# Normalise, transpose and modulate hand-off: half-row signalling of xhat and a different engine split for the first hT_hi chunk

A Trainium2 kernel in raw Bass, reviewed for correctness before it was run.

## The reference

~~~python
import jax, jax.numpy as jnp
from jax import lax
import numpy as np
D_MODEL = 1024
BATCH = 1
SEQ = 256
DEPTH = 2
N_MIXERS = 3
Q_BLOCK = 128
ROPE_THETA = 500000.0
EPS = 1e-6
MAX_POS_OFFSET = 4096
SB_HEADS = 8
SB_HEAD_DIM = D_MODEL // SB_HEADS
MLA_HEADS = 8
MLA_Q_LORA = 256
MLA_KV_LORA = 128
MLA_NOPE_DIM = 128
MLA_ROPE_DIM = 64
MLA_V_DIM = D_MODEL // MLA_HEADS
DSA_HEADS = 8
DSA_KV_HEADS = 2
DSA_HEAD_DIM = 128
DSA_ROT_DIM = DSA_HEAD_DIM // 4
IDX_HEADS = 8
IDX_DIM = 64
IDX_ROT_DIM = IDX_DIM // 4
DSA_TOPK_MAX = 256
DSA_IN_WIDTH = (DSA_HEADS * DSA_HEAD_DIM + 2 * DSA_KV_HEADS * DSA_HEAD_DIM
                + IDX_HEADS * IDX_DIM + IDX_DIM + IDX_HEADS)
D_FF = 2816
N_EXPERTS = 8
TOP_K = 2
D_FF_EXPERT = 1408
kernel_name = 'hybrid_sb_mla_dsa_moe_adaln'
def _n_layers_of(period, phase):
    return len(range(phase, DEPTH, period))
def _rmsnorm(x, g):
    xf = x.astype(jnp.float32)
    y = xf * lax.rsqrt(jnp.mean(xf * xf, axis=-1, keepdims=True) + EPS)
    return (y * g.astype(jnp.float32)).astype(x.dtype)
def _rope_tables(positions, rot_dim):
    inv_freq = ROPE_THETA ** (-jnp.arange(0, rot_dim, 2, dtype=jnp.float32) / rot_dim)
    ang = positions.astype(jnp.float32)[..., None] * inv_freq
    return jnp.cos(ang), jnp.sin(ang)
def _apply_rope(x, cos, sin):
    rot = 2 * cos.shape[-1]
    if x.ndim == 4:
        cos, sin = cos[:, :, None, :], sin[:, :, None, :]
    xr = x[..., :rot].astype(jnp.float32)
    x1, x2 = xr[..., :rot // 2], xr[..., rot // 2:]
    xr = jnp.concatenate([x1 * cos - x2 * sin, x2 * cos + x1 * sin], axis=-1).astype(x.dtype)
    return jnp.concatenate([xr, x[..., rot:]], axis=-1)
def _swiglu(h, w_gu, w_down):
    a, b = jnp.split(h @ w_gu, 2, axis=-1)
    return (jax.nn.silu(a) * b) @ w_down
def _stick_breaking(h, w_in, w_out):
    B, S, _ = h.shape
    q, k, v = jnp.split((h @ w_in).reshape(B, S, 3 * SB_HEADS, SB_HEAD_DIM), 3, axis=2)
    scale = SB_HEAD_DIM ** -0.5
    outs = []
    for start in range(0, S, Q_BLOCK):
        end = start + Q_BLOCK
        z = jnp.einsum('bqhd,bkhd->bhqk', q[:, start:end], k[:, :end]).astype(jnp.float32) * scale
        mask = jnp.arange(end)[None, :] < jnp.arange(start, end)[:, None]
        log_beta = jax.nn.log_sigmoid(z)
        log_fail = jnp.where(mask, jax.nn.log_sigmoid(-z), 0.0)
        tail = lax.cumsum(log_fail, axis=3, reverse=True) - log_fail
        a = jnp.where(mask, jnp.exp(log_beta + tail), 0.0)
        outs.append(jnp.einsum('bhqk,bkhd->bqhd', a.astype(v.dtype), v[:, :end]))
    o = jnp.concatenate(outs, axis=1).reshape(B, S, SB_HEADS * SB_HEAD_DIM)
    return o @ w_out
def _causal_softmax_attention(q, k, v, scale):
    S = q.shape[1]
    outs = []
    for start in range(0, S, Q_BLOCK):
        end = start + Q_BLOCK
        s = jnp.einsum('bqhd,bkhd->bhqk', q[:, start:end], k[:, :end]).astype(jnp.float32) * scale
        mask = jnp.arange(end)[None, :] <= jnp.arange(start, end)[:, None]
        p = jax.nn.softmax(jnp.where(mask, s, -jnp.inf), axis=-1)
        outs.append(jnp.einsum('bhqk,bkhd->bqhd', p.astype(v.dtype), v[:, :end]))
    return jnp.concatenate(outs, axis=1)
def _mla(h, cos, sin, w_in, g_q, w_q_up, g_kv, w_kv_up, w_out):
    B, S, _ = h.shape
    c_q, c_kv, k_rope = jnp.split(h @ w_in, [MLA_Q_LORA, MLA_Q_LORA + MLA_KV_LORA], axis=-1)
    q = (_rmsnorm(c_q, g_q) @ w_q_up).reshape(B, S, MLA_HEADS, MLA_NOPE_DIM + MLA_ROPE_DIM)
    q_nope, q_rope = jnp.split(q, [MLA_NOPE_DIM], axis=-1)
    kv = (_rmsnorm(c_kv, g_kv) @ w_kv_up).reshape(B, S, MLA_HEADS, MLA_NOPE_DIM + MLA_V_DIM)
    k_nope, v = jnp.split(kv, [MLA_NOPE_DIM], axis=-1)
    q_rope = _apply_rope(q_rope, cos, sin)
    k_rope = _apply_rope(k_rope, cos, sin)
    q = jnp.concatenate([q_nope, q_rope], axis=-1)
    k = jnp.concatenate([k_nope, jnp.broadcast_to(k_rope[:, :, None, :], (B, S, MLA_HEADS, MLA_ROPE_DIM))], axis=-1)
    o = _causal_softmax_attention(q, k, v, (MLA_NOPE_DIM + MLA_ROPE_DIM) ** -0.5)
    return o.reshape(B, S, MLA_HEADS * MLA_V_DIM) @ w_out
def _dsa(h, cos_a, sin_a, cos_i, sin_i, w_in, g_kidx, w_out):
    B, S, _ = h.shape
    widths = [DSA_HEADS * DSA_HEAD_DIM, DSA_KV_HEADS * DSA_HEAD_DIM, DSA_KV_HEADS * DSA_HEAD_DIM,
              IDX_HEADS * IDX_DIM, IDX_DIM]
    cuts = [int(i) for i in np.cumsum(widths)]
    q, k, v, q_idx, k_idx, w_idx = jnp.split(h @ w_in, cuts, axis=-1)
    q = _apply_rope(q.reshape(B, S, DSA_HEADS, DSA_HEAD_DIM), cos_a, sin_a)
    k = _apply_rope(k.reshape(B, S, DSA_KV_HEADS, DSA_HEAD_DIM), cos_a, sin_a)
    v = v.reshape(B, S, DSA_KV_HEADS, DSA_HEAD_DIM)
    q_idx = _apply_rope(q_idx.reshape(B, S, IDX_HEADS, IDX_DIM), cos_i, sin_i)
    k_idx = _apply_rope(_rmsnorm(k_idx, g_kidx), cos_i, sin_i)
    w_idx = w_idx.astype(jnp.float32) * (IDX_HEADS ** -0.5)
    n_sel = min(DSA_TOPK_MAX, S // 4)
    group = DSA_HEADS // DSA_KV_HEADS
    gather = jax.vmap(lambda t, i: t[i])
    outs = []
    for start in range(0, S, Q_BLOCK):
        end = start + Q_BLOCK
        n_keys = min(S, max(end, n_sel))
        q_pos = jnp.arange(start, end)
        logits = jnp.einsum('bqhd,bkd->bqhk', q_idx[:, start:end], k_idx[:, :n_keys]).astype(jnp.float32) * IDX_DIM ** -0.5
        score = jnp.einsum('bqhk,bqh->bqk', jax.nn.relu(logits), w_idx[:, start:end])
        score = jnp.where(jnp.arange(n_keys)[None, None, :] <= q_pos[None, :, None], score, -jnp.inf)
        _, sel = lax.top_k(score, n_sel)
        valid = sel <= q_pos[None, :, None]
        k_sel = gather(k, sel)
        v_sel = gather(v, sel)
        qg = q[:, start:end].reshape(B, Q_BLOCK, DSA_KV_HEADS, group, DSA_HEAD_DIM)
        s = jnp.einsum('bqgnd,bqkgd->bqgnk', qg, k_sel).astype(jnp.float32) * DSA_HEAD_DIM ** -0.5
        p = jax.nn.softmax(jnp.where(valid[:, :, None, None, :], s, -jnp.inf), axis=-1)
        o = jnp.einsum('bqgnk,bqkgd->bqgnd', p.astype(v.dtype), v_sel)
        outs.append(o.reshape(B, Q_BLOCK, DSA_HEADS * DSA_HEAD_DIM))
    return jnp.concatenate(outs, axis=1) @ w_out
def _moe(h, w_router, b_router, w_gu, w_down):
    logits = (h @ w_router).astype(jnp.float32) + b_router.astype(jnp.float32)
    top_vals, top_idx = lax.top_k(logits, TOP_K)
    top_w = jax.nn.softmax(top_vals, axis=-1)
    gates = jnp.sum(jax.nn.one_hot(top_idx, N_EXPERTS, dtype=jnp.float32) * top_w[..., None], axis=-2)
    out = jnp.zeros_like(h)
    for e in range(N_EXPERTS):
        out = out + gates[..., e:e + 1].astype(h.dtype) * _swiglu(h, w_gu[e], w_down[e])
    return out
def setup_inputs(seed: int = 0) -> dict:
    key = jax.random.key(seed)
    keys = iter(jax.random.split(key, 40))
    def nrm(shape, scale):
        return jax.random.normal(next(keys), shape, jnp.float32) * scale
    def gain(shape):
        return 1.0 + nrm(shape, 0.02)
    d = D_MODEL
    n_a, n_b, n_c = _n_layers_of(N_MIXERS, 0), _n_layers_of(N_MIXERS, 1), _n_layers_of(N_MIXERS, 2)
    n_dense, n_moe = _n_layers_of(2, 0), _n_layers_of(2, 1)
    x = nrm((BATCH, SEQ, d), 1.0)
    c = nrm((BATCH, d), 1.0)
    offset = jax.random.randint(next(keys), (BATCH, 1), 0, MAX_POS_OFFSET, dtype=jnp.int32)
    positions = offset + jnp.arange(SEQ, dtype=jnp.int32)[None, :]
    return {
        'x': x,
        'c': c,
        'positions': positions,
        'ada_w': nrm((DEPTH, d, 6 * d), 0.5 * d ** -0.5),
        'ada_b': nrm((DEPTH, 6 * d), 0.02),
        'norm_g': gain((DEPTH, 4, d)),
        'sb_w_in': nrm((n_a, d, 3 * SB_HEADS * SB_HEAD_DIM), d ** -0.5),
        'sb_w_out': nrm((n_a, SB_HEADS * SB_HEAD_DIM, d), (SB_HEADS * SB_HEAD_DIM) ** -0.5),
        'mla_w_in': nrm((n_b, d, MLA_Q_LORA + MLA_KV_LORA + MLA_ROPE_DIM), d ** -0.5),
        'mla_g_q': gain((n_b, MLA_Q_LORA)),
        'mla_w_q_up': nrm((n_b, MLA_Q_LORA, MLA_HEADS * (MLA_NOPE_DIM + MLA_ROPE_DIM)), MLA_Q_LORA ** -0.5),
        'mla_g_kv': gain((n_b, MLA_KV_LORA)),
        'mla_w_kv_up': nrm((n_b, MLA_KV_LORA, MLA_HEADS * (MLA_NOPE_DIM + MLA_V_DIM)), MLA_KV_LORA ** -0.5),
        'mla_w_out': nrm((n_b, MLA_HEADS * MLA_V_DIM, d), (MLA_HEADS * MLA_V_DIM) ** -0.5),
        'dsa_w_in': nrm((n_c, d, DSA_IN_WIDTH), d ** -0.5),
        'dsa_g_kidx': gain((n_c, IDX_DIM)),
        'dsa_w_out': nrm((n_c, DSA_HEADS * DSA_HEAD_DIM, d), (DSA_HEADS * DSA_HEAD_DIM) ** -0.5),
        'ffn_w_gu': nrm((n_dense, d, 2 * D_FF), d ** -0.5),
        'ffn_w_down': nrm((n_dense, D_FF, d), D_FF ** -0.5),
        'moe_w_router': nrm((n_moe, d, N_EXPERTS), d ** -0.5),
        'moe_b_router': nrm((n_moe, N_EXPERTS), 0.01),
        'moe_w_gu': nrm((n_moe, N_EXPERTS, d, 2 * D_FF_EXPERT), d ** -0.5),
        'moe_w_down': nrm((n_moe, N_EXPERTS, D_FF_EXPERT, d), D_FF_EXPERT ** -0.5),
    }
def reference(x, c, positions, ada_w, ada_b, norm_g, sb_w_in, sb_w_out, mla_w_in, mla_g_q,
              mla_w_q_up, mla_g_kv, mla_w_kv_up, mla_w_out, dsa_w_in, dsa_g_kidx, dsa_w_out,
              ffn_w_gu, ffn_w_down, moe_w_router, moe_b_router, moe_w_gu, moe_w_down):
    cond = jax.nn.silu(c)
    cos_m, sin_m = _rope_tables(positions, MLA_ROPE_DIM)
    cos_a, sin_a = _rope_tables(positions, DSA_ROT_DIM)
    cos_i, sin_i = _rope_tables(positions, IDX_ROT_DIM)
    counters = [0, 0, 0]
    for layer in range(DEPTH):
        mod = (cond @ ada_w[layer] + ada_b[layer])[:, None, :]
        sh_m, sc_m, g_m, sh_f, sc_f, g_f = jnp.split(mod, 6, axis=-1)
        gn = norm_g[layer]
        h = _rmsnorm(x, gn[0]) * (1.0 + sc_m) + sh_m
        kind = layer % N_MIXERS
        j = counters[kind]
        counters[kind] += 1
        if kind == 0:
            y = _stick_breaking(h, sb_w_in[j], sb_w_out[j])
        elif kind == 1:
            y = _mla(h, cos_m, sin_m, mla_w_in[j], mla_g_q[j], mla_w_q_up[j], mla_g_kv[j],
                     mla_w_kv_up[j], mla_w_out[j])
        else:
            y = _dsa(h, cos_a, sin_a, cos_i, sin_i, dsa_w_in[j], dsa_g_kidx[j], dsa_w_out[j])
        x = x + g_m * _rmsnorm(y, gn[1])
        h = _rmsnorm(x, gn[2]) * (1.0 + sc_f) + sh_f
        f = layer // 2
        if layer % 2 == 0:
            y = _swiglu(h, ffn_w_gu[f], ffn_w_down[f])
        else:
            y = _moe(h, moe_w_router[f], moe_b_router[f], moe_w_gu[f], moe_w_down[f])
        x = x + g_f * _rmsnorm(y, gn[3])
    return x
_drawn_inputs = setup_inputs
def setup_inputs(seed=0):
    import zlib
    import numpy as np
    out = dict(_drawn_inputs(seed))
    spreads = {}
    factors = {'mla_g_q': 5.632, 'mla_g_kv': 3.383, 'moe_b_router': 3.139}
    for name, (base, spread) in spreads.items():
        noise = np.random.default_rng([zlib.crc32(name.encode()), seed]).standard_normal(out[name].shape)
        drawn = base * np.exp(spread * noise) if base else spread * noise
        out[name] = __import__('jax').numpy.asarray(drawn.astype(out[name].dtype))
    for name, factor in factors.items():
        out[name] = (out[name] * factor).astype(out[name].dtype)
    return out
~~~

## The kernel before

This version passed the check below.

Parts that the change does not touch are left out, as marked.

~~~python
from contextlib import ExitStack
import concourse.bass as bass
from concourse import mybir
F32 = mybir.dt.float32
F32R = mybir.dt.float32r
I32 = mybir.dt.int32
ALU = mybir.AluOpType
ACT = mybir.ActivationFunctionType
AX = mybir.AxisListType
P = 128
T = 256
TC = T // P
D = 1024
DC = D // P
EPS = 1e-6
SB_H = 8
FF = 2816
FG = FF // 256
FC = FF // P
MLA_H = 8
QL, KVL, NOPE, ROPE = 256, 128, 128, 64
HR = ROPE // 2
MLA_IN = QL + KVL + ROPE
QW = NOPE + ROPE
KVW = 2 * P
E = 8
EF = 1408
EFC = EF // P
EW = (4, 4, 3)
EG = len(EW)
ED = (EFC + 1) // 2
VISITS = 2 * E
LW = 96
CAP = P
R = 6
PIECE = 2048
FAR = 2.0 ** 100
MAGIC = 12582912.0
TWO_PI = 6.283185307179586
PI_A, PI_B = 6.28125, 0.0019350051879882812
PI_C = TWO_PI - PI_A - PI_B
PI_MAX = 3.1415925
QKV_ORDER = ((0, 0), (1, 0), (2, 0), (0, 1), (1, 1), (2, 1), (3, 0), (3, 1), (4, 0), (4, 1), (5, 0), (5, 1))
QK_DONE = tuple(QKV_ORDER.index((g, 1)) + 1 for g in range(4))
COND_ROW = 20
NROWS = 21
def trunk(nc, x_d, c_d, pos_d, ada_w, ada_b, norm_g, sb_w_in, sb_w_out, mla_w_in, mla_g_q, mla_w_q_up,
# ... lines 48 to 99 left out
    NG = 4 * EG
    NK = NG + ED
    assert NK % R == 0 and NK % 3 == 0
    gw = [n * P for n in EW]
    f0 = [sum(EW[:j]) for j in range(EG)]
# ... lines 105 to 119 left out
    with ctx:
# ... lines 121 to 130 left out
        xhat_at = cursor[0]
        xhat = sb("xhat", [P, TC, D])
        hT_at = cursor[0]
        hT_hi = sb("hT_hi", [P, DC, T], F32R)
        hT_lo = sb("hT_lo", [P, DC, T], F32R)
        gate = [sb(f"gate{w}", [P, D]) for w in range(2)]
# ... lines 137 to 152 left out
        ssq = sb("ssq", [P, 8, TC])
        rstd = sb("rstd", [P, 8, TC])
        warm_out = sb("warm_out", [1, 16])
        ident_r = sb("ident_r", [P, P], F32R)
# ... lines 157 to 194 left out
        base = cursor[0]
        t32 = sb("t32", [P, DC, T], at=base + 36864)
        junk = sb("junk", [P, D], at=base)
        ang = sb("ang", [P, 2, TC, HR], at=base + 4096)
# ... lines 199 to 253 left out
        NB = 3
        m_hi = w_hi + [sb("m_hi2", [P, PIECE], F32R, at=acc_at + 8192)]
        m_lo = w_lo + [sb("m_lo2", [P, PIECE], F32R, at=acc_at + 16384)]
        x_rows = nc.dram_tensor("x_rows", [(VISITS + 1) * P, D], F32, kind="Internal").ap()
        y_rows = nc.dram_tensor("y_rows", [(VISITS + 1) * P, D], F32, kind="Internal").ap()
        assert base + 45056 <= nc.sbuf_usable_end, (base, nc.sbuf_usable_end)
        ps = ctx.enter_context(nc.psum_tensor("ps", [P, 8, 512], F32))
        def sem(name):
            return ctx.enter_context(nc.semaphore(name))
        landed = [sem(f"landed{r}") for r in range(R)]
        s_x, s_rows, s_small, s_out = sem("s_x"), sem("s_rows"), sem("s_small"), sem("s_out")
        freed = sem("freed")
        hi_done = sem("hi_done")
        used = sem("used")
        consts, idn, turn_ok = sem("consts"), sem("idn"), sem("turn_ok")
        s_lat = sem("s_lat")
        c0_done = sem("c0_done")
        freqT, freq_ok = sem("freqT"), sem("freq_ok")
        rowsT = sem("rowsT")
        cols_ok = sem("cols_ok")
        gated_0 = sem("gated_0")
        y6_ok, out_half = sem("y6_ok"), sem("out_half")
        sqa_done, base_ok, gated_ok = sem("sqa_done"), sem("base_ok"), sem("gated_ok")
        cond_ok, ada_half, x47_ok, acc_ok = sem("cond_ok"), sem("ada_half"), sem("x47_ok"), sem("acc_ok")
        mod_mm, mod_ok = sem("mod_mm"), sem("mod_ok")
        gate_mm, gate_ok, bias_in = sem("gate_mm"), sem("gate_ok"), sem("bias_in")
        s_gain = [sem(f"s_gain{w}") for w in range(2)]
        ss_done, root_done, eps_ok = sem("ss_done"), sem("root_done"), sem("eps_ok")
        rstd_done = sem("rstd_done")
        x_done = sem("x_done")
        xhat_done = sem("xhat_done")
        tr_done = sem("tr_done")
        t_done, t_act, hThi, hTlo = sem("t_done"), sem("t_act"), sem("hThi"), sem("hTlo")
        kr_read, qr_read, e_x01, macc_a = sem("kr_read"), sem("qr_read"), sem("e_x01"), sem("macc_a")
        ev_qkv, v_c0 = sem("ev_qkv"), sem("v_c0")
        z_mm, ln_ok, sp_ok, sphi, splo = sem("z_mm"), sem("ln_ok"), sem("sp_ok"), sem("sphi"), sem("splo")
        tail_mm, a_ok, pv_mm, ev_v, unseen_ok = (sem("tail_mm"), sem("a_ok"), sem("pv_mm"), sem("ev_v"),
                                                 sem("unseen_ok"))
        oT_hi, oT_lo = sem("oT_hi"), sem("oT_lo")
        sil_ok, hid_ok = sem("sil_ok"), sem("hid_ok")
        gThi, gTlo = sem("gThi"), sem("gTlo")
        trig_a, trig_ok = sem("trig_a"), sem("trig_ok")
        trig_mm, trigT_ok = sem("trig_mm"), sem("trigT_ok")
        lat_q, cT_ok, cThi, cTlo, sq_ok = sem("lat_q"), sem("cT_ok"), sem("cThi"), sem("cTlo"), sem("sq_ok")
        kt_ok, swr_ok = sem("kt_ok"), sem("swr_ok")
        sum_mm, root_kv_ok, qs_ok = sem("sum_mm"), sem("root_kv_ok"), sem("qs_ok")
        kra_ok, kr_mm, kr_ok = sem("kra_ok"), sem("kr_mm"), sem("kr_ok")
        qr_up, qra_ok, qr_mm, qr_ok = sem("qr_up"), sem("qra_ok"), sem("qr_mm"), sem("qr_ok")
        q_up_mm, qT_ok, k_up_mm, kT_a, kT_d = sem("q_up_mm"), sem("qT_ok"), sem("k_up_mm"), sem("kT_a"), sem("kT_d")
        v_mm, v_a, v_d, pad_ok = sem("v_mm"), sem("v_a"), sem("v_d"), sem("pad_ok")
        s_mm, smax_ok, exp_ok, prob_ok, pT_mm, pT_d, pT_a = (sem("s_mm"), sem("smax_ok"), sem("exp_ok"), sem("prob_ok"),
                                                             sem("pT_mm"), sem("pT_d"), sem("pT_a"))
        xr_mm, xr_a, xr_d, bias_mm, bias_ok, mod_r = (sem("xr_mm"), sem("xr_a"), sem("xr_d"), sem("bias_mm"),
                                                      sem("bias_ok"), sem("mod_r"))
        lg_mm, wt_a, wt_ok, member_ok, pos_mm, visit_ok = (sem("lg_mm"), sem("wt_a"), sem("wt_ok"),
                                                           sem("member_ok"), sem("pos_mm"), sem("visit_ok"))
        row_ok, s_rows_x, s_xe, comb_ok = sem("row_ok"), sem("s_rows_x"), sem("s_xe"), sem("comb_ok")
        s_blank = sem("s_blank")
        sel0_ok = sem("sel0_ok")
        sel_ok, sel_mm, selT_ok = sem("sel_ok"), sem("sel_mm"), sem("selT_ok")
        ylhi, yllo, yl_mm = sem("ylhi"), sem("yllo"), sem("yl_mm")
# ... lines 315 to 326 left out
        mod_no = {part: n + 1 for n, part in enumerate(((0, 0), (0, 1), (0, 2), (0, 3), (1, 0), (1, 1), (3, 0), (2, 0), (2, 1), (3, 1)))}
        t_before = (0, 4, 7)
        h_before = (0, 8, 14)
        def wait_piece(eng, n):
# ... lines 331 to 339 left out
        def paired_piece(n, third, q):
            if third == 2:
                seg = 4 + q // 4
                return ring[n % R][:, :].rearrange("p (k n) -> p k n", k=2), acc[:, seg * D:(seg + 1) * D]
            half = slice(512 * (q // 4), 512 * (q // 4) + 512)
            return (ring[n % R][:, :].rearrange("p (k s n) -> p k s n", k=2, s=2),
                    acc[:, 0:2 * D].rearrange("p (s n) -> p s n", s=2)[:, :, half])
        def chain(eng, step_sem):
            count = [0]
# ... lines 349 to 387 left out
        def _(pool):
# ... lines 389 to 425 left out
            for n in range(2):
                half = slice(ROPE * (1 - n), ROPE * (2 - n))
                pool.memset(krT[half, n, :], 0.0).then_inc(pad_ok, 1)
                pool.wait_ge(pad_ok, n + 1)
            pool.iota(slot_no[:, :], pattern=[[1, P]], base=0, channel_multiplier=0,
                      allow_small_or_imprecise_dtypes=True).then_inc(consts, 1)
            pool.wait_ge(s_blank, 32)
            pool.wait_ge(xhat_done, TC * 4)
            pool.wait_ge(row_ok, 1)
            for r in range(2):
                for c in range(TC):
                    n = TC * r + c
                    pool.indirect_dma_start(x_rows, bass.IndirectOffsetOnAxis(ap=row_in[:, n:n + 1], axis=0),
                                            xhat[:, c, :], None).then_inc(s_rows_x, 16)
            pool.wait_ge(s_rows_x, 16 * 2 * TC)
            pool.wait_ge(visit_ok, 1)
# ... lines 442 to 459 left out
            pool.wait_ge(comb_ok, 1)
            pool.tensor_tensor(xhat[:, 0, :], macc[:, 0, :], gate[1][:, :], ALU.mult).then_inc(gated_0, 1)
        @block.scalar
        def _(act):
# ... lines 464 to 484 left out
            def root(u, c, width=D):
                act.wait_ge(ss_done, TC * u + c + 1)
                act.activation(rstd[:, u, c:c + 1], ssq[:, u, c:c + 1], ACT.Sqrt, scale=1.0 / width,
                               bias=eps[:, 0:1]).then_inc(root_done, 1)
            def branch_squares(u, q, b0, m, out=junk, halves=range(TC)):
                for c in range(TC):
                    if c == 0:
# ... lines 492 to 495 left out
                    root(q, c)
                for c in halves:
                    act.wait_ge(x_done, TC * x_norm[u] + c + 1)
                    squares(u, c, x[:, c, :], out)
# ... lines 500 to 511 left out
            def late_squares(i, q, b0, m, out):
                act.wait_ge(base_ok, i + 1)
                for c in range(TC):
# ... lines 515 to 521 left out
                    act.wait_ge(ss_done, TC * q + c + 1)
                    act.activation(rstd[:, q, c:c + 1], ssq[:, q, c:c + 1], ACT.Sqrt, scale=1.0 / D,
                                   bias=base_a[:, i, c:c + 1]).then_inc(root_done, 1)
            def new_squares(u, i, out, halves=range(TC)):
                act.wait_ge(sqa_done, 2 * i + TC)
                for c in halves:
                    act.wait_ge(x_done, TC * x_norm[u] + c + 1)
                    squares(u, c, x[:, c, :], out)
# ... lines 530 to 535 left out
            def copy_later_rows():
                for b in range(2):
                    act.wait_ge(tr_done, 3 + b)
                    act.activation(t32[:, 4 + 2 * b:6 + 2 * b, :].rearrange("p k t -> p (k t)"), ps[:, 6 + b, :], ACT.Copy)\
                        .then_inc(x47_ok, 1)
            def modulated_hi(v, b0=0, first_half=True, second_half=True):
                def modulate(k):
                    act.wait_ge(tr_done, 4 * v + k // 2 + 1)
                    if v == 0 and k >= 4:
                        act.wait_ge(x47_ok, 2)
                        act.wait_ge(mod_ok, mod_no[0, 3])
                        rows_T = t32[:, k, :]
                    else:
                        act.wait_ge(mod_ok, mod_no[v, 1])
                        rows_T = ps[:, b0 + k // 2, (k % 2) * T:(k % 2 + 1) * T]
                    return act.activation(t32[:, k, :], rows_T, ACT.Identity,
                                          scale=scale[:, v, k:k + 1], bias=shift[:, v, k:k + 1])
                def upper(k0, k1):
                    act.activation(hT_hi[:, k0:k1, :], t32[:, k0:k1, :], ACT.Copy).then_inc(hThi, 1)
                if first_half:
                    modulated_first(v, modulate, upper)
                if second_half and v == 0:
                    modulate(6)
                    act.wait_ge(t_done, 3)
                    upper(4, 5)
                    modulate(7).then_inc(t_act, 1)
                    act.wait_ge(t_done, 4)
                    upper(5, 6)
                    act.wait_ge(t_act, 3)
                    upper(6, 7)
                    upper(7, 8)
                elif second_half:
                    modulate(4)
                    modulate(5).then_inc(t_act, 1)
                    act.wait_ge(t_act, 3 * v + 3)
                    upper(4, 6)
                    act.wait_ge(t_done, t_before[v] + 3)
                    upper(6, 8)
            def modulated_first(v, modulate, upper):
                modulate(2).then_inc(t_act, 1)
                for k in range(2):
                    act.wait_ge(t_done, t_before[v] + k + 1)
                    upper(k, k + 1)
                act.wait_ge(t_act, 3 * v + 1)
                upper(2, 3)
                modulate(3).then_inc(t_act, 1)
                act.wait_ge(t_act, 3 * v + 2)
                upper(3, 4)
            def head_hi(g):
                act.wait_ge(pv_mm, g + 1)
                act.activation(hT_hi[:, 4 * g:4 * g + 4, :].rearrange("p h t -> p (h t)"),
                               ps[:, 2 * g:2 * g + 2, :].rearrange("p b n -> p (b n)"), ACT.Copy).then_inc(oT_hi, 1)
            act.wait_ge(consts, 1)
            warm(ACT.Silu)
            act.wait_ge(cols_ok, 1)
            act.activation(cond[:, :], cols[:, :, COND_ROW], ACT.Silu).then_inc(cond_ok, 1)
            warm(ACT.Sqrt)
            act.wait_ge(s_x, 16)
            for c in range(TC):
                squares(0, c, x[:, c, :])
            act.wait_ge(eps_ok, 1)
            for c in range(TC):
                root(0, c)
            for c in range(TC):
                act.wait_ge(rstd_done, c + 1)
                act.activation(xhat[:, c, :], x[:, c, :], ACT.Copy, scale=rstd[:, 0, c:c + 1]).then_inc(xhat_done, 1)
            act.dma_start(wr[:, :, :], w_router[0].rearrange("(k p) n -> p k n", p=P)).then_inc(s_small, 16)
            act.dma_start(br[:, :], b_router).then_inc(s_small, 16)
            hi(0)
            copy_later_rows()
            modulated_hi(0, 4, second_half=False)
            hi(1)
            hi(2)
# ... lines 609 to 654 left out
            M = first["sb_out"]
# ... lines 656 to 668 left out
            M = first["gu"]
# ... lines 670 to 682 left out
            M = first["down"]
# ... lines 684 to 690 left out
            M = first["mla_in"]
# ... lines 692 to 730 left out
            M = first["mla_out"]
# ... lines 732 to 747 left out
            def pair_hi(u):
                act.wait_ge(pv_mm, 2 + u + 1)
                act.activation(hT_hi[:, 2 * u:2 * u + 2, :], ps[:, 2 * u:2 * u + 2, 0:T], ACT.Copy).then_inc(oT_hi, 1)
            for u in range(4):
                exps(u)
# ... lines 753 to 777 left out
            for c in range(TC):
                act.wait_ge(rstd_done, TC * 6 + c + 1)
                act.activation(xhat[:, c, :], x[:, c, :], ACT.Copy, scale=rstd[:, 6, c:c + 1]).then_inc(xhat_done, 1)
            ehi(0, 1)
            warm(ACT.Exp)
# ... lines 783 to 864 left out
            for c in range(TC):
                for h in range(2):
                    act.wait_ge(out_half, 2 * c + h + 1)
                    half = slice(512 * h, 512 * h + 512)
                    act.dma_start(out_d[0, c * P:(c + 1) * P, half], x[:, c, half]).then_inc(s_out, 16)
            act.wait_ge(s_out, 64)
        @block.vector
        def _(dve):
# ... lines 873 to 882 left out
            def ada(count):
                for _ in range(count):
                    n = pieces[0]
                    assert stream[n][0] == "ada"
                    layer, third, k = stream[n][1]
                    if layer == 0 and third == 2:
                        ada_pair()
                        continue
# ... lines 891 to 895 left out
                    else:
                        dve.wait_ge(freed, n)
                        dve.scalar_tensor_tensor(dst, ring[n % R][:, :], cond[:, k:k + 1], dst, ALU.mult,
                                                 ALU.add).then_inc(freed, 1)
            pairs = [0]
            def ada_pair():
                n = pieces[0]
                layer, third, q = stream[n][1]
                assert stream[n][0] == "ada" and layer == 0 and third != 1
                pieces[0] += 1
                piece, dst = paired_piece(n, third, q)
                wait_piece(dve, n)
                for a in range(2):
                    k = 2 * (q % 4) + a
                    if k == 0:
                        ins = dve.tensor_scalar(dst, piece[:, 0], cond[:, 0:1], None, ALU.mult)
                    else:
                        if a == 0:
                            dve.wait_ge(freed, n)
                        else:
                            dve.wait_ge(ada_half, pairs[0])
                        ins = dve.scalar_tensor_tensor(dst, piece[:, a], cond[:, k:k + 1], dst, ALU.mult, ALU.add)
                    ins.then_inc(freed if a else ada_half, 1)
                    pairs[0] += 1 - a
            def inverse_root(u, c):
                dve.wait_ge(root_done, TC * u + c + 1)
                dve.reciprocal(rstd[:, u, c:c + 1], rstd[:, u, c:c + 1]).then_inc(rstd_done, 1)
            def rms(u, c):
                inverse_root(u, c)
                dve.wait_ge(rstd_done, TC * u + c + 1)
            def normalise(u, halves=range(TC)):
                for c in halves:
                    rms(u, c)
                    dve.tensor_scalar(xhat[:, c, :], x[:, c, :], rstd[:, u, c:c + 1], None, ALU.mult)\
                        .then_inc(xhat_done, 1)
            def modulated(v, b0=0, first_half=True, second_half=True):
                def modulate(k):
                    dve.wait_ge(tr_done, 4 * v + k // 2 + 1)
                    if v == 0 and k >= 4:
                        dve.wait_ge(x47_ok, 2)
                        rows_T = t32[:, k, :]
                    else:
                        rows_T = ps[:, b0 + k // 2, (k % 2) * T:(k % 2 + 1) * T]
                    return dve.tensor_scalar(t32[:, k, :], rows_T, scale[:, v, k:k + 1], shift[:, v, k:k + 1], ALU.mult,
                                             ALU.add)
                def lower(n, k0, k1):
                    dve.wait_ge(hThi, h_before[v] + n + 1)
                    dve.tensor_tensor(hT_lo[:, k0:k1, :], t32[:, k0:k1, :], hT_hi[:, k0:k1, :].bitcast(F32),
                                      ALU.subtract).then_inc(hTlo, 1)
                if first_half:
                    for k in range(2):
                        modulate(k).then_inc(t_done, 1)
                    for k in range(4):
                        lower(k, k, k + 1)
                if second_half and v == 0:
                    for k in (4, 5):
                        modulate(k).then_inc(t_done, 1)
                    for k in range(4, 8):
                        lower(k, k, k + 1)
                elif second_half:
                    modulate(6)
                    modulate(7).then_inc(t_done, 1)
                    lower(4, 4, 6)
                    lower(5, 6, 8)
            def mod_shift(v, b, at=0):
                l, w = divmod(v, 2)
                dve.wait_ge(mod_mm, mod_no[v, 0])
                dve.tensor_tensor(shift[:, v, :], ps[:, b, at:at + DC], cols[:, :, bias_row(l, 3 * w)], ALU.add)\
                    .then_inc(mod_ok, 1)
            def mod_scale(v, b, at=0):
                l, w = divmod(v, 2)
                dve.wait_ge(mod_mm, mod_no[v, 1])
                link(dve.tensor_tensor(scale[:, v, :], ps[:, b, at + DC:at + 2 * DC], cols[:, :, bias_row(l, 3 * w + 1)],
                                       ALU.add))
                dve.scalar_tensor_tensor(scale[:, v, :], scale[:, v, :], 1.0, cols[:, :, 12 + 4 * l + 2 * w],
                                         ALU.add, ALU.mult).then_inc(mod_ok, 1)
                dve.wait_ge(mod_ok, mod_no[v, 1])
            def mod_cols(v, b):
                dve.wait_ge(mod_mm, mod_no[v, 1])
                mod_shift(v, b)
                mod_scale(v, b)
            def gate_rows(n, b0):
                l, w = gates[n]
# ... lines 979 to 981 left out
                dve.tensor_tensor(g, ps[:, b0:b0 + 2, :], g, ALU.mult).then_inc(gate_ok, 1)
            def residual(q, u, srcs, w, halves=range(TC)):
                for c in halves:
                    rms(u, c)
                    dst, g = xhat[:, c, :], gate[w][:, :]
                    if len(srcs[c].shape) == 3:
                        dst, g = (a.rearrange("p (a b) -> p a b", a=2) for a in (dst, g))
                    link(dve.scalar_tensor_tensor(dst, srcs[c], rstd[:, u, c:c + 1], g, ALU.mult, ALU.mult))
                    dve.tensor_tensor(x[:, c, :], x[:, c, :], xhat[:, c, :], ALU.add).then_inc(x_done, 1)
                    dve.wait_ge(x_done, TC * q + c + 1)
            def gated(i, q, c, h, b0, w):
                if h == 0:
                    dve.wait_ge(sqa_done, 2 * i + c + 1)
                else:
                    dve.wait_ge(ss_done, TC * q + c + 1)
                half = slice(512 * h, 512 * h + 512)
                dve.tensor_tensor(xhat[:, c, half], ps[:, b0 + 2 * c + h, :], gate[w][:, half], ALU.mult).then_inc(gated_ok, 1)
            def settle(i, n, q, c):
                rms(q, c)
                dve.wait_ge(gated_ok, 4 * i + TC + c + 1)
                dve.scalar_tensor_tensor(x[:, c, :], xhat[:, c, :], rstd[:, q, c:c + 1], x[:, c, :], ALU.mult,
                                         ALU.add).then_inc(x_done, 1)
                dve.wait_ge(x_done, TC * n + c + 1)
# ... lines 1005 to 1011 left out
            def head_lo(g):
                dve.wait_ge(oT_hi, g + 1)
                out, hi = (t[:, 4 * g:4 * g + 4, :].rearrange("p h t -> p (h t)") for t in (hT_lo, hT_hi))
                dve.tensor_tensor(out, ps[:, 2 * g:2 * g + 2, :].rearrange("p b n -> p (b n)"), hi.bitcast(F32),
                                  ALU.subtract).then_inc(oT_lo, 1)
# ... lines 1017 to 1028 left out
            def mod_half(a, sums):
                part = slice(4 * a, 4 * a + 4)
                dve.wait_ge(mod_mm, mod_no[0, 2 * a + 1])
                dve.tensor_tensor(shift[:, 0, part], sums[0], cols[:, part, bias_row(0, 0)], ALU.add).then_inc(mod_ok, 1)
# ... lines 1033 to 1118 left out
            M = first["sb_out"]
# ... lines 1120 to 1131 left out
            gated_residual(0, 0, 1, 4, 0)
            normalise(2)
            mod_cols(1, 0)
            modulated(1, 4)
            lo(M + 5)
            M = first["gu"]
# ... lines 1138 to 1154 left out
            M = first["down"]
# ... lines 1156 to 1164 left out
            M = first["mla_in"]
            lo(M)
            residual(1, 3, [ps[:, 4:6, :], ps[:, 6:8, :]], 1)
            normalise(4)
            mod_cols(2, 0)
            modulated(2, 4)
# ... lines 1171 to 1182 left out
            for n in range(2):
                half = slice(ROPE * n, ROPE * (n + 1))
                ins = dve.tensor_tensor(krT[half, n, :], kra[half, :], trigT[half, 0, :], ALU.mult)
            ins.then_inc(kr_ok, 1)
            lo(M + 3)
# ... lines 1188 to 1207 left out
            for n in range(2):
                half = slice(ROPE * n, ROPE * (n + 1))
                ins = dve.tensor_tensor(krT[half, n, :], krT[half, n, :], kt[half, :], ALU.add)
            ins.then_inc(kr_ok, 1)
            dve.wait_ge(qr_read, 1)
# ... lines 1213 to 1218 left out
            M = first["mla_out"]
# ... lines 1220 to 1252 left out
            def pair_lo(u):
                dve.wait_ge(oT_hi, 2 + u + 1)
                dve.tensor_tensor(hT_lo[:, 2 * u:2 * u + 2, :], ps[:, 2 * u:2 * u + 2, 0:T],
                                  hT_hi[:, 2 * u:2 * u + 2, :].bitcast(F32), ALU.subtract).then_inc(oT_lo, 1)
            row_max(0)
            lo(M + 1)
# ... lines 1259 to 1288 left out
            for c in range(TC):
                rms(6, c)
            dve.wait_ge(lg_mm, 1)
            dve.wait_ge(bias_ok, 1)
            for c in range(TC):
                ins = dve.scalar_tensor_tensor(lg[:, c, :], ps[:, 0, c * LW:c * LW + E], rstd[:, 6, c:c + 1], lg_add[:, :],
                                               ALU.mult, ALU.add)
            link(ins)
# ... lines 1297 to 1421 left out
            dve.wait_ge(comb_ok, 2)
            link(dve.tensor_tensor(xhat[:, 1, :], macc[:, 1, :], gate[1][:, :], ALU.mult))
            for c in range(TC):
                rms(7, c)
                if c == 0:
                    dve.wait_ge(gated_0, 1)
                for h in range(2):
                    half = slice(512 * h, 512 * h + 512)
                    dve.scalar_tensor_tensor(x[:, c, half], xhat[:, c, half], rstd[:, 7, c:c + 1], x[:, c, half], ALU.mult,
                                             ALU.add).then_inc(out_half, 1)
            assert pieces[0] == N0
        @block.tensor
        def _(pe):
# ... lines 1435 to 1438 left out
            def product(m, k0, groups, a_hi, a_lo, begin, end, signal_c0=None, second_half=None):
# ... lines 1440 to 1445 left out
                for c in range(TC):
                    if c == 1 and second_half is not None:
                        pe.wait_ge(*second_half)
                    for c0, cn, out in groups:
                        for k in range(kc):
                            ins = three(out(c), a_hi[:, k0 + k, c * P:(c + 1) * P], a_lo[:, k0 + k, c * P:(c + 1) * P],
                                        bh[:, k, c0:c0 + cn], bl[:, k, c0:c0 + cn],
                                        begin and k == 0, end and k == kc - 1)
                    if signal_c0 is not None and c == 0:
                        ins.then_inc(signal_c0, 1)
                ins.then_inc(used, 1)
            def product_T(m, k0, b0, begin, end, v=None, half_way=None, by_k=False, behind_third=None):
# ... lines 1458 to 1460 left out
                def one(f, k):
                    o = ps[:, b0 + f // 2, (f % 2) * T:(f % 2 + 1) * T]
                    w_h, w_l = bh[:, k, f * P:(f + 1) * P], bl[:, k, f * P:(f + 1) * P]
                    pe.matmul(o, w_h, hT_hi[:, k0 + k, :], start=(begin and k == 0 and f % 2 == 0), stop=False,
                              skip_group_check=True)
                    pe.matmul(o, w_h, hT_lo[:, k0 + k, :], start=False, stop=False, skip_group_check=True)
                    return pe.matmul(o, w_l, hT_hi[:, k0 + k, :], start=False, stop=(end and k == 3 and f % 2 == 1),
                                     skip_group_check=True)
                if v is not None and (k0 == 0 or by_k):
                    for k in range(4):
                        pe.wait_ge(hTlo, h_before[v] + (k + 1 if k0 == 0 else 5 + k if v == 0 else 5 + k // 2))
                        for f in range(4):
                            ins = one(f, k)
                else:
                    for f in range(4):
                        if f == 3 and behind_third is not None:
                            behind_third()
                        for k in range(4):
                            if v is not None and f == 0 and k % 2 == 0:
                                pe.wait_ge(hTlo, h_before[v] + 5 + k // 2)
                            ins = one(f, k)
                        if f == 1 and half_way is not None:
                            ins.then_inc(half_way, 1)
                ins.then_inc(used, 1)
            def keep_clock(n, b=7):
                for _ in range(n):
                    pe.matmul(ps[:, b, 0:P], ones[:, :], ones[:, :], start=True, stop=True)
            def transpose_xhat(v, b0=0, between=None):
                for c in range(TC):
                    if c and between is not None:
                        keep_clock(*between)
                    pe.wait_ge(xhat_done, TC * v + c + 1)
                    for b in range(4):
                        for a in range(2):
                            k = 2 * b + a
                            ins = pe.transpose(ps[:, b0 + b, a * T + c * P:a * T + (c + 1) * P],
                                               xhat[:, c, k * P:(k + 1) * P], ident[:, :])
                        if c + 1 == TC:
                            ins.then_inc(tr_done, 1)
            def mod_columns(v, b, parts=range(2), at=0, width=1):
                l, w = divmod(v, 2)
                for s in parts:
                    for k in range(DC):
                        ins = pe.matmul(ps[:, b, at + s * DC + k:at + s * DC + k + width],
                                        acc[:, (3 * w + s) * D + k * P:(3 * w + s) * D + (k + 1) * P],
                                        ones[:, 0:width], start=True, stop=True)
                    ins.then_inc(mod_mm, 1)
            def gate_spread(n, b0, parts=range(2)):
                s = 3 * gates[n][1] + 2
                pe.wait_ge(bias_in, 16 * (n + 1))
                for a in parts:
                    ins = pe.matmul(ps[:, b0 + a, :], ones[:, :], acc[:, s * D + a * 512:s * D + (a + 1) * 512],
                                    start=True, stop=True)
                if a == 1:
                    ins.then_inc(gate_mm, 1)
            def ada_ready(l, thirds):
                pe.wait_ge(freed, ada_no[(l, thirds, DC - 1)] + 1)
            def bank(base_, step):
                return lambda c: ps[:, base_ + step * c, :]
            pe.wait_ge(idn, 1)
            pe.wait_ge(consts, 10)
            pe.wait_ge(s_rows, 16 * 4)
            for k in range(DC):
                ins = pe.transpose(ps[:, 1, k * NROWS:(k + 1) * NROWS], rows[0:NROWS, k * P:(k + 1) * P],
# ... lines 1525 to 1606 left out
            def value_product(g, h, second_half=None):
                product(8 + 2 * g + h, 4 * h, [(0, 512, bank(6, 1))], hT_hi, hT_lo, h == 0, h == 1,
                        v_c0 if h == 1 else None, second_half)
            pe.wait_ge(unseen_ok, 1)
# ... lines 1611 to 1623 left out
            M = first["sb_out"]
            pe.wait_ge(oT_lo, 1)
            pe.wait_ge(a_ok, 2)
            product(M, 0, [(0, 512, bank(4, 2))], hT_hi, hT_lo, True, False, second_half=(ev_v, 3))
            pe.wait_ge(ev_v, 4)
            stick_values(1)
            product(M + 1, 0, [(0, 512, bank(5, 2))], hT_hi, hT_lo, True, False)
            pe.wait_ge(oT_lo, 2)
            product(M + 2, 4, [(0, 512, bank(4, 2))], hT_hi, hT_lo, False, True)
            gate_spread(0, 0)
            product(M + 3, 4, [(0, 512, bank(5, 2))], hT_hi, hT_lo, False, True, c0_done)
            pe.wait_ge(gate_ok, 1)
            pe.wait_ge(freed, ada_no[0, 2, 3] + 1)
# ... lines 1637 to 1642 left out
            M = first["gu"]
# ... lines 1644 to 1650 left out
            M = first["down"]
            halves = [(0, 512, bank(4, 2)), (512, 512, bank(5, 2))]
            pe.wait_ge(gate_ok, 2)
            for d in range(FG):
# ... lines 1655 to 1658 left out
                pe.wait_ge(gTlo, d + 1)
                product(M + d, 2 * d, halves, gT_hi, gT_lo, d == 0, d == FG - 1, c0_done if d == FG - 1 else None)
            ada_ready(1, 2)
            pe.wait_ge(hid_ok, FG)
# ... lines 1663 to 1677 left out
            M = first["mla_in"]
            for h in range(2):
                product_T(M + h, 4 * h, 0, h == 0, h == 1, v=2, half_way=lat_q if h == 1 else None)
            def latents_up(o, n, width, f, ks, begin):
                w_h, w_l = (w[n % 2][:, :].rearrange("p (k n) -> p k n", k=1) for w in (w_hi, w_lo))
                for k, row in enumerate(ks):
                    w = slice(k * width + f * P, k * width + (f + 1) * P)
                    pe.matmul(o, w_h[:, 0, w], cT_hi[:, row, :], start=begin and k == 0, stop=False, skip_group_check=True)
                    pe.matmul(o, w_h[:, 0, w], cT_lo[:, row, :], start=False, stop=False, skip_group_check=True)
                    ins = pe.matmul(o, w_l[:, 0, w], cT_hi[:, row, :], start=False, stop=k + 1 == len(ks),
# ... lines 1688 to 1734 left out
            for c in range(TC):
                for a in range(2):
                    w = slice(1024 + a * 512, 1024 + (a + 1) * 512)
                    ins = three(ps[:, 4 + 2 * c + a, :], cT_hi[:, 2, c * P:(c + 1) * P], cT_lo[:, 2, c * P:(c + 1) * P],
                                w_hi[(M + 4) % 2][:, w], w_lo[(M + 4) % 2][:, w], True, True)
# ... lines 1740 to 1764 left out
            M = first["mla_out"]
            def out_half(g, h):
                product(M + 2 * h + g, 4 * h, [(0, 512, bank(g, 2))], hT_hi, hT_lo, h == 0, h == 1)
            pe.wait_ge(kr_ok, 2)
            pe.wait_ge(qr_ok, 2)
# ... lines 1770 to 1835 left out
            keep_clock(5, 6)
            pe.wait_ge(xhat_done, TC * 4)
            for c in range(TC):
                pe.wait_ge(sel0_ok, c + 1)
# ... lines 1840 to 1941 left out
def kernel(**inputs):
# ... lines 1943 to 1947 left out
    def given(name, a):
        a = np.ascontiguousarray(a)
        arrays["in_" + name] = a
        args.append(nc.dram_tensor("in_" + name, a.shape, mybir.dt.from_np(a.dtype), kind="ExternalInput").ap())
# ... lines 1952 to 1992 left out
    out = nc.dram_tensor("out", (1, T, D), F32, kind="ExternalOutput").ap()
# ... lines 1994 to 1996 left out
~~~

## The change

The change shortens the path from a finished residual to the first matmul of the next projection. The second row tile of `xhat` is normalised in two 512-column halves with a new semaphore `xhat_half`, so the PE can transpose the first half while VectorE still works on the second. VectorE also makes the rounded upper part of chunk 0 itself with a `tensor_copy`. The first `hT_hi`/`hT_lo` pair is then ready without a round trip through ScalarE, and ScalarE keeps chunks 1 to 3.

~~~diff
--- before.py
+++ after.py
@@ -280,9 +280,9 @@
         s_gain = [sem(f"s_gain{w}") for w in range(2)]
         ss_done, root_done, eps_ok = sem("ss_done"), sem("root_done"), sem("eps_ok")
         rstd_done = sem("rstd_done")
         x_done = sem("x_done")
-        xhat_done = sem("xhat_done")
+        xhat_done, xhat_half = sem("xhat_done"), sem("xhat_half")
         tr_done = sem("tr_done")
         t_done, t_act, hThi, hTlo = sem("t_done"), sem("t_act"), sem("hThi"), sem("hTlo")
         kr_read, qr_read, e_x01, macc_a = sem("kr_read"), sem("qr_read"), sem("e_x01"), sem("macc_a")
         ev_qkv, v_c0 = sem("ev_qkv"), sem("v_c0")
@@ -572,11 +572,10 @@
                     act.wait_ge(t_done, t_before[v] + 3)
                     upper(6, 8)
             def modulated_first(v, modulate, upper):
                 modulate(2).then_inc(t_act, 1)
-                for k in range(2):
-                    act.wait_ge(t_done, t_before[v] + k + 1)
-                    upper(k, k + 1)
+                act.wait_ge(t_done, t_before[v] + 2)
+                upper(1, 2)
                 act.wait_ge(t_act, 3 * v + 1)
                 upper(2, 3)
                 modulate(3).then_inc(t_act, 1)
                 act.wait_ge(t_act, 3 * v + 2)
@@ -922,13 +921,16 @@
                 dve.reciprocal(rstd[:, u, c:c + 1], rstd[:, u, c:c + 1]).then_inc(rstd_done, 1)
             def rms(u, c):
                 inverse_root(u, c)
                 dve.wait_ge(rstd_done, TC * u + c + 1)
-            def normalise(u, halves=range(TC)):
-                for c in halves:
-                    rms(u, c)
-                    dve.tensor_scalar(xhat[:, c, :], x[:, c, :], rstd[:, u, c:c + 1], None, ALU.mult)\
-                        .then_inc(xhat_done, 1)
+            def normalise(u):
+                rms(u, 0)
+                dve.tensor_scalar(xhat[:, 0, :], x[:, 0, :], rstd[:, u, 0:1], None, ALU.mult).then_inc(xhat_done, 1)
+                rms(u, 1)
+                for h in range(2):
+                    half = slice(512 * h, 512 * h + 512)
+                    dve.tensor_scalar(xhat[:, 1, half], x[:, 1, half], rstd[:, u, 1:2], None, ALU.mult)\
+                        .then_inc(xhat_done if h else xhat_half, 1)
             def modulated(v, b0=0, first_half=True, second_half=True):
                 def modulate(k):
                     dve.wait_ge(tr_done, 4 * v + k // 2 + 1)
                     if v == 0 and k >= 4:
@@ -942,11 +944,14 @@
                     dve.wait_ge(hThi, h_before[v] + n + 1)
                     dve.tensor_tensor(hT_lo[:, k0:k1, :], t32[:, k0:k1, :], hT_hi[:, k0:k1, :].bitcast(F32),
                                       ALU.subtract).then_inc(hTlo, 1)
                 if first_half:
-                    for k in range(2):
-                        modulate(k).then_inc(t_done, 1)
-                    for k in range(4):
+                    modulate(0).then_inc(t_done, 1)
+                    dve.wait_ge(t_done, t_before[v] + 1)
+                    dve.tensor_copy(hT_hi[:, 0, :], t32[:, 0, :]).then_inc(hThi, 1)
+                    lower(0, 0, 1)
+                    modulate(1).then_inc(t_done, 1)
+                    for k in range(1, 4):
                         lower(k, k, k + 1)
                 if second_half and v == 0:
                     for k in (4, 5):
                         modulate(k).then_inc(t_done, 1)
@@ -1488,10 +1493,15 @@
             def transpose_xhat(v, b0=0, between=None):
                 for c in range(TC):
                     if c and between is not None:
                         keep_clock(*between)
-                    pe.wait_ge(xhat_done, TC * v + c + 1)
+                    if v and c:
+                        pe.wait_ge(xhat_half, v)
+                    else:
+                        pe.wait_ge(xhat_done, TC * v + c + 1)
                     for b in range(4):
+                        if v and c and b == 2:
+                            pe.wait_ge(xhat_done, TC * v + c + 1)
                         for a in range(2):
                             k = 2 * b + a
                             ins = pe.transpose(ps[:, b0 + b, a * T + c * P:a * T + (c + 1) * P],
                                                xhat[:, c, k * P:(k + 1) * P], ident[:, :])
~~~

## The check

The check is the build for the chip, then a run in the instruction-level simulator with its race detector on. The run must end, and the outputs must be finite and agree with the reference within bounds. The ways it can end:

A. it passes
B. a data race: two accesses to the same memory (SBUF, PSUM or DRAM) that nothing orders, a PSUM bank conflict among them
C. a semaphore race: a wait that different increments can meet, or an increment or clear that is not ordered with a wait and can change what the wait sees
D. deadlock or hang: instructions wait on each other for ever, whether the build finds the cycle, the simulator stops, or the run times out
E. NaN or inf turns up in an output or on the way
F. wrong values: finite, but they differ from the reference by more than the check allows
G. a read of memory that was never written or still holds another tile's data, or an access out of bounds
H. the build refuses the kernel: no space, an operand or instruction that the hardware rules do not allow, or a check of the builder such as low-precision accumulation
I. the chip stops the program with an error

## The review, before the run

**`hThi` now has two incrementing engines.** This is the riskiest part.
- In each first half VectorE adds 1 (the copy of chunk 0). ScalarE adds 3: `upper(1, 2)`, `upper(2, 3)`, `upper(3, 4)`. The sum is still 4.
- The totals stay 8 for v=0 and 6 for v=1, matching `h_before = (0, 8, 14)`.
- `lower(0, 0, 1)` waits for `h_before[v] + 1`. ScalarE cannot meet that wait early. Its first increment follows `act.wait_ge(t_done, t_before[v] + 2)`, and the second `t_done` comes from `modulate(1)`, which VectorE issues only after that wait.
- Earlier ScalarE increments are closed too. VectorE's last `lower` of v=0 waits for 8 and of v=1 for 14. Each count therefore has one possible source.

**`t_done`.** Only VectorE increments it: 2+2 for v=0 and 2+1 for v=1, so `t_before = (0, 4, 7)` holds. VectorE's own wait for `t_before[v] + 1` orders `modulate(0)` before the copy reads `t32[:, 0, :]`. There is no cycle: ScalarE's `modulate(2)` needs only `tr_done` and `mod_ok`, and VectorE's first `hThi` wait is met by its own copy.

**`hT_hi[:, 0, :]` is written by VectorE instead of ScalarE.**
- Earlier PE readers finish before `tr_done`, because the PE runs in order and VectorE waits for `4 * v + 1`. The same wait already protected `hT_lo`.
- ScalarE's earlier writes in `head_hi` reach VectorE through `oT_hi`.
- Later ScalarE writes in `head_hi` and `pair_hi` follow `pv_mm`, which lies behind the PE's `hTlo` waits.
- The PE sees the copy through `hTlo`, since `lower(0)` waited for `hThi`.

**`xhat_half`.**
- It is incremented once per `normalise`. The visible calls are `normalise(2)` and `normalise(4)`, so it reads 1 for v=1 and 2 for v=2, as `pe.wait_ge(xhat_half, v)` needs.
- v=0 takes the old wait, because ScalarE writes `xhat` there.
- Banks b=0,1 use k=0..3, columns 0 to 511, exactly half 0. At b == 2 the PE waits for `xhat_done >= TC * v + 2`.
- The half that VectorE still writes is disjoint from the half being read.
- `xhat_done` still gains 2 per pass, so the later `TC * 4` waits hold.

**Earlier transposes.** Row tile 0 already wrote all four banks after `TC * v + 1`, so the earlier second tile opens no new bank conflict. ScalarE can pass `tr_done` sooner. For v=1 and v=2, `mod_ok` still holds it until VectorE has finished `normalise` and `mod_cols`.

**Least trusted place: `hTlo` now rises before `modulate(1)` runs.**
- The PE can start the first `product_T` while VectorE still reads bank `b0` for chunk 1. That would collide if the product wrote bank 4.
- For v=2 the product uses banks 0 and 1 (`product_T(M + h, 4 * h, 0, ...)`), while the transposes sit at 4 to 7.
- For v=1 the transposes also sit at 4 to 7, and banks 6 and 7 are needed until the second half. The product must therefore sit below 4.
- For v=0 the call is not shown. At k=0 a product already wrote two banks before ScalarE's `modulate(3)` had read bank 5. An output on banks 4 and 5 would have collided in the version that passed. Only an odd start at bank 3 would newly break, and the two-bank groups make that unlikely.

**Numerics.** `tensor_copy` from F32 into an F32R tile converts on output, as VectorE's F32R `hT_lo` writes do. `lower` subtracts the value actually stored, so a rounding difference from ScalarE is carried in `hT_lo`.

**Build.** The operands are plain [128, 256] and [128, 512] slices starting at partition 0. The visible declarations make roughly 135 semaphores, short of the 256 on the core, of which some are reserved. Dropping the `halves` argument breaks no visible caller.

Chances: A 88%, B 4%, C 3%, D 1%, E 0.5%, F 2%, G 0.5%, H 1%, I 0%.
Forecast: A.

## The result

The version passed the check. It also gave the right result on a Trainium2 chip.

## An earlier try

An earlier version of this change failed with a data race:

~~~text
PsumBankConflict: PSUM bank conflict (core 0): Activation READ(ps) and the earlier DVE READ(ps) both use PSUM bank 4, partitions 0-31, and nothing orders them: the earlier instruction is DVE instruction #23 and engine Activation is only synchronized with DVE instructions through #21. Two engines may not access one 2048-byte PSUM bank within the same 32-partition quadrant at the same time, reads included and whether or not their bytes overlap (here partitions 0-127 on DVE and 0-127 on Activation): the bank is one single-ported RAM per partition and the hardware does not arbitrate. On trn2 the NEFF runs to completion and NRT reports TRAINIUM_NC_ERROR_TYPE_PSUM_COLLISION (NRT_EXEC_COMPLETED_WITH_ERR, code 1004), a colliding read can return corrupted data and a colliding Activation or DVE write is mostly dropped; measured for every pairing of a PE write, an Activation read or write and a DVE read or write in one block, clean across quadrants and across banks. Order the two with a semaphore wait, or put them on different banks. (neuron-cc's scheduler fences such pairs, in a pass concourse does not run; Tile serializes the accesses to each PSUM bank.)
[cut]
~~~

From that version to this one:

~~~diff
--- before.py
+++ after.py
@@ -547,47 +547,45 @@
                         rows_T = t32[:, k, :]
                     else:
                         act.wait_ge(mod_ok, mod_no[v, 1])
                         rows_T = ps[:, b0 + k // 2, (k % 2) * T:(k % 2 + 1) * T]
                     return act.activation(t32[:, k, :], rows_T, ACT.Identity,
                                           scale=scale[:, v, k:k + 1], bias=shift[:, v, k:k + 1])
                 def upper(k0, k1):
                     act.activation(hT_hi[:, k0:k1, :], t32[:, k0:k1, :], ACT.Copy).then_inc(hThi, 1)
                 if first_half:
-                    modulated_first(v, b0, modulate)
+                    modulated_first(v, modulate, upper)
                 if second_half and v == 0:
                     modulate(6)
                     act.wait_ge(t_done, 3)
                     upper(4, 5)
                     modulate(7).then_inc(t_act, 1)
                     act.wait_ge(t_done, 4)
                     upper(5, 6)
                     act.wait_ge(t_act, 3)
                     upper(6, 7)
                     upper(7, 8)
                 elif second_half:
                     modulate(4)
                     modulate(5).then_inc(t_act, 1)
                     act.wait_ge(t_act, 3 * v + 3)
                     upper(4, 6)
                     act.wait_ge(t_done, t_before[v] + 3)
                     upper(6, 8)
-            def modulated_first(v, b0, modulate):
-                def turned_upper(k):
-                    act.wait_ge(tr_done, 4 * v + k // 2 + 1)
-                    act.wait_ge(mod_ok, mod_no[v, 1])
-                    act.activation(hT_hi[:, k, :], ps[:, b0 + k // 2, (k % 2) * T:(k % 2 + 1) * T], ACT.Identity,
-                                   scale=scale[:, v, k:k + 1], bias=shift[:, v, k:k + 1]).then_inc(hThi, 1)
-                turned_upper(0)
-                turned_upper(1)
-                for k in range(2, 4):
-                    modulate(k).then_inc(t_act, 1)
-                    turned_upper(k)
+            def modulated_first(v, modulate, upper):
+                modulate(2).then_inc(t_act, 1)
+                act.wait_ge(t_done, t_before[v] + 2)
+                upper(1, 2)
+                act.wait_ge(t_act, 3 * v + 1)
+                upper(2, 3)
+                modulate(3).then_inc(t_act, 1)
+                act.wait_ge(t_act, 3 * v + 2)
+                upper(3, 4)
             def head_hi(g):
                 act.wait_ge(pv_mm, g + 1)
                 act.activation(hT_hi[:, 4 * g:4 * g + 4, :].rearrange("p h t -> p (h t)"),
                                ps[:, 2 * g:2 * g + 2, :].rearrange("p b n -> p (b n)"), ACT.Copy).then_inc(oT_hi, 1)
             act.wait_ge(consts, 1)
             warm(ACT.Silu)
             act.wait_ge(cols_ok, 1)
             act.activation(cond[:, :], cols[:, :, COND_ROW], ACT.Silu).then_inc(cond_ok, 1)
             warm(ACT.Sqrt)
@@ -941,24 +939,24 @@
                     else:
                         rows_T = ps[:, b0 + k // 2, (k % 2) * T:(k % 2 + 1) * T]
                     return dve.tensor_scalar(t32[:, k, :], rows_T, scale[:, v, k:k + 1], shift[:, v, k:k + 1], ALU.mult,
                                              ALU.add)
                 def lower(n, k0, k1):
                     dve.wait_ge(hThi, h_before[v] + n + 1)
                     dve.tensor_tensor(hT_lo[:, k0:k1, :], t32[:, k0:k1, :], hT_hi[:, k0:k1, :].bitcast(F32),
                                       ALU.subtract).then_inc(hTlo, 1)
                 if first_half:
-                    for k in range(2):
-                        modulate(k).then_inc(t_done, 1)
-                        dve.wait_ge(t_done, t_before[v] + k + 1)
-                        lower(k, k, k + 1)
-                    for k in range(2, 4):
-                        dve.wait_ge(t_act, 3 * v + k - 1)
+                    modulate(0).then_inc(t_done, 1)
+                    dve.wait_ge(t_done, t_before[v] + 1)
+                    dve.tensor_copy(hT_hi[:, 0, :], t32[:, 0, :]).then_inc(hThi, 1)
+                    lower(0, 0, 1)
+                    modulate(1).then_inc(t_done, 1)
+                    for k in range(1, 4):
                         lower(k, k, k + 1)
                 if second_half and v == 0:
                     for k in (4, 5):
                         modulate(k).then_inc(t_done, 1)
                     for k in range(4, 8):
                         lower(k, k, k + 1)
                 elif second_half:
                     modulate(6)
                     modulate(7).then_inc(t_done, 1)
~~~

## Which parts matter

Each of these was run through the same check:

- the change without its part at lines 946 to 948 (from `for k in range(2):`) of the kernel before: read memory that it had not written, or went out of bounds ("RuntimeError: Attempt to read data for sbuf tensor hT_hi_61 (id: 18) accessed memory that's uninitialized")
- the change without its part at lines 1492 to 1494 (from `pe.wait_ge(xhat_done, TC * v + c + 1)`) of the kernel before: passed the check

## Why

**PSUM banks of the two readers.** The earlier try decides this place.
- Chunk k sits in bank `b0 + k // 2`, and `b0` is 4, as in `modulated_hi(0, 4, second_half=False)` and `modulated(1, 4)`. Chunks 0 and 1 are in bank 4, chunks 2 and 3 in bank 5.
- In the earlier try `turned_upper(0)` and `turned_upper(1)` read bank 4 on ScalarE, while VectorE's `modulate(0)` and `modulate(1)` read it too. `lower(0, 0, 1)`, through its `hThi` wait, put `modulate(1)` behind `turned_upper(0)`. Nothing ordered `turned_upper(0)` with `modulate(0)`, or `turned_upper(1)` with either `modulate`: ScalarE waited there for the PE's `tr_done` and for `mod_ok`, not for those reads. The tool reported two reads of bank 4.
- In this version VectorE makes the upper part from SBUF: `dve.tensor_copy(hT_hi[:, 0, :], t32[:, 0, :])`. ScalarE's `upper(1, 2)` also reads `t32`. In the first half bank 4 is read by VectorE alone and bank 5 by ScalarE alone.

**The shared count `hThi`.**
- VectorE's copy adds 1, and ScalarE's three `upper` calls in `modulated_first` add 3. The first half still gives 4, as `h_before = (0, 8, 14)` needs.
- `lower(0, 0, 1)` waits for `h_before[v] + 1` and must be met by the copy. It is, because `upper(1, 2)` stands behind `act.wait_ge(t_done, t_before[v] + 2)`, and VectorE issues `modulate(1)` only after `lower(0, 0, 1)`.
- The run without VectorE's part drops the copy and goes back to the other order. Both `modulate` calls come first, so `upper(1, 2)` supplies the increment that `lower(0, 0, 1)` waits for. Nobody has written chunk 0, and the simulator refuses the read of `hT_hi`.
- A smaller slip is to keep the copy but put `modulate(1)` before it. Either engine's increment could then meet the wait. Not run.

**VectorE reading its own result.** `dve.wait_ge(t_done, t_before[v] + 1)` stands between `modulate(0)` and the copy, and the `hThi` wait stands between the copy and the subtraction. The Trainium skill's page "VectorE: DVE Perf Modes" says that program order alone does not make such a read safe. Dropping the first wait would leave that read unordered; not run.

**The halves of `xhat`.**
- Each `normalise` adds one to `xhat_half`, on the first half of row tile 1. The visible calls `normalise(2)` and `normalise(4)` make it 1 and 2, which `pe.wait_ge(xhat_half, v)` asks for v=1 and v=2. For v=0, where ScalarE writes `xhat`, the old wait is kept.
- Banks offset 0 and 1 use k=0..3, which are columns 0 to 511. The wait at `b == 2` guards columns 512 to 1023. Without it the PE could read the half that VectorE is still writing; not run.
- The run with the PE's part put back to the old wait passed. The early start is therefore not needed for the result. It is there to let the PE begin sooner.

**The PE starting early on chunk 0.** `hTlo` now rises before `modulate(1)` has read bank 4. For v=2 the product writes banks 0 and 1 (`product_T(M + h, 4 * h, 0, ...)`). The product calls for v=0 and v=1 are not printed. The passing run, race detector on, is what closes them.

**Not settled.** No run separates the copy from the new place of `modulate(1)`, and no run tests the wait at `b == 2` alone. No timing is shown, so the gain is not shown either.

## On a chip

By the Trainium skill's "PSUM — Partial Sum Buffer" page the hardware does not arbitrate a bank conflict, and colliding reads can return wrong data, so the bank order has to hold under the chip's own timing. A simulator pass also leaves open whether VectorE's write of `hT_hi` as F32R rounds on silicon as modelled; by the code, `lower` subtracts the stored value, so a small difference would go into `hT_lo`. The chip run gave the right result, so neither did visible harm in that run; it does not show how VectorE rounds, since `hT_lo` would take up a small difference.

## The review in hindsight

The forecast was right. The step that decided it was the count on `hThi`: "ScalarE cannot meet that wait early", justified by `modulate(1)` being issued after `lower(0, 0, 1)`. The run without VectorE's part lacks the copy as well as that order, so it does not test the order alone. There `upper(1, 2)` meets the wait, and chunk 0 of `hT_hi` is read unwritten.

The account of `xhat_half` also holds. The run with the PE's part put back passed, so the old wait was sufficient and the new one lets the PE start sooner.

There is one gap, though the change leaves the banks that these two engines read as they were in the version that passed. The review worked out PE writes against readers but never said which banks ScalarE and VectorE read against each other. That is where the earlier try failed, on bank 4. The printed code closes it by `rows_T = ps[:, b0 + k // 2, ...]`: VectorE takes chunks 0 and 1 and ScalarE takes 2 and 3. A line saying so would have closed the bank question between the two readers.

The place named as least trusted, the PE starting while VectorE still reads bank `b0`, was a fair choice. For v=0 it rested partly on the earlier version having passed, since the call is left out.

## What to carry to other kernels

When work moves from one engine to another, list for each PSUM bank every engine that touches it, reads included, and find the wait between each pair. An unordered read by another engine of the same bank and 32-partition quadrant conflicts like a write, while a copy from SBUF to SBUF does not touch the bank. When a semaphore gains a second incrementing engine, matching totals are not enough: for each wait, show that the other engine's increment cannot arrive first and stand in for the one that was meant.
